# A change to a kernel

A Trainium2 kernel in Tile for eight cores. Each change is traced through the code before it is run; then its result is given, and at the end why.

## The inputs

From the reference program:

~~~python
D_MODEL = 1024
BATCH = 1
SEQ = 512
DEPTH = 2
CHUNK = 64
N_META = 16
N_HEADS_A = 8
HEAD_DIM = 64
D_A = N_HEADS_A * HEAD_DIM
N_IDX_HEADS = 8
IDX_DIM = HEAD_DIM
TOPK_MAX = 256
POOL_WINDOWS = (2, 4, 8, 16)
N_POOL_GROUPS = len(POOL_WINDOWS)
D_B = D_MODEL // 2
POOL_GROUP_DIM = D_B // N_POOL_GROUPS
Q_BLOCK = 128
ROPE_THETA = 10000.0
EPS = 1e-6
NEG_INF = -1e30
IN_WIDTHS = (D_A, HEAD_DIM, HEAD_DIM, D_A, D_B, D_B, N_IDX_HEADS * IDX_DIM, IDX_DIM, N_IDX_HEADS, 2 * D_MODEL)
D_IN = sum(IN_WIDTHS)
kernel_name = 'hybrid_dsa_pool_gated_block'
_drawn_inputs = setup_float32
def setup_float32(seed: int = 0) -> dict:
    key = jax.random.key(0)
    ks = jax.random.split(key, 12)
    def nrm(k, shape, scale):
        return scale * jax.random.normal(k, shape, jnp.float32)
    return {
        'x': nrm(ks[0], (BATCH, SEQ, D_MODEL), 1.0),
        'meta_tokens': nrm(ks[1], (N_META, D_MODEL), 1.0),
        'norm_gain': 1.0 + nrm(ks[2], (DEPTH, D_MODEL), 0.05),
        'w_in': nrm(ks[3], (DEPTH, D_MODEL, D_IN), D_MODEL ** -0.5),
        'q_norm_gain': 1.0 + nrm(ks[4], (DEPTH, HEAD_DIM), 0.05),
        'k_norm_gain': 1.0 + nrm(ks[5], (DEPTH, HEAD_DIM), 0.05),
        'pool_w': nrm(ks[6], (DEPTH, N_POOL_GROUPS, POOL_GROUP_DIM, POOL_GROUP_DIM), POOL_GROUP_DIM ** -0.5),
        'pool_b': nrm(ks[7], (DEPTH, D_B), 0.02),
        'pool_scale': 1.0 + nrm(ks[8], (DEPTH, D_B), 0.1),
        'w_branch_a': nrm(ks[9], (DEPTH, D_A, D_MODEL), D_A ** -0.5),
        'w_branch_b': nrm(ks[10], (DEPTH, D_B, D_MODEL), D_B ** -0.5),
        'w_out': nrm(ks[11], (DEPTH, D_MODEL, D_MODEL), D_MODEL ** -0.5),
    }
def setup_float32(seed=0):
    import zlib
    import numpy as np
    out = dict(_drawn_inputs(seed))
    spreads = {}
    factors = {'q_norm_gain': 8.0, 'k_norm_gain': 8.0, 'pool_b': 6.016}
    for name, (base, spread) in spreads.items():
        noise = np.random.default_rng([zlib.crc32(name.encode()), seed]).standard_normal(out[name].shape)
        drawn = base * np.exp(spread * noise) if base else spread * noise
        out[name] = jnp.asarray(drawn.astype(out[name].dtype))
    for name, factor in factors.items():
        out[name] = (out[name] * factor).astype(out[name].dtype)
    return out
def setup_inputs():
    return {k: jnp.asarray(v).astype(jnp.bfloat16) for k, v in setup_float32(0).items()}
~~~

## The kernel

This version passes the check below. Parts that the changes do not touch are left out, as marked.

~~~python
import ml_dtypes
import numpy as np
from concourse import mybir
import concourse.bass as bass
from concourse.dve_ops import TENSOR_TENSOR_REDUCE_ADD_MIN
BF = mybir.dt.bfloat16
F16 = mybir.dt.float16
F32 = mybir.dt.float32
F32R = mybir.dt.float32r
A = mybir.AluOpType
AF = mybir.ActivationFunctionType
GROUPS = [list(range(8))]
NT = 80
EPS = 1e-6
NR = 11
def input_shard_spec():
    return {"x": (None, ("core_a", "core_b", "hbm"), None)}
def _core_tables():
    inv = (1.0 / (np.float32(10000.0) ** (np.arange(0, 64, 2, dtype=np.float32) / np.float32(64)))).astype(np.float32)
    tab = np.zeros((8, 128, 160 + 264), np.float32)
    for c in range(8):
        pos = np.concatenate([16 + 64 * c + np.arange(64), np.arange(16)]).astype(np.float32)
        ang = (pos[:, None] * inv[None, :]).astype(np.float32)
        cos, sin = np.cos(ang).astype(np.float32).T, np.sin(ang).astype(np.float32).T
        tab[c, :, 0:80] = np.concatenate([cos, cos, cos, cos], 0)
        tab[c, :, 80:160] = np.concatenate([sin, sin, sin, sin], 0)
        for half in range(2):
            own = (64 * np.arange(8)[:, None] + 32 * half + np.arange(32)[None, :]).reshape(-1)
            order = (1, -1)[half]
            idx = np.concatenate([16 + own, 8 * half + np.arange(8)][::order])
            vis = np.concatenate([own // 64 <= c, np.ones(8, bool)][::order])
            tab[c, 64 * half : 64 * half + 64, 160:] = np.where(vis, -(idx * 1e-30), -1e30)[None, :]
    return tab.reshape(8 * 128, 424)
def _common_tables():
    ident = np.eye(128, dtype=np.float32)
    q = np.arange(128) % 64
    pair = (q[:, None] == q[None, :]).astype(np.float32)
    rot = np.zeros((128, 128), np.float32)
    for b in (0, 64):
        for d in range(32):
            rot[b + d + 32, b + d] = -1.0
            rot[b + d, b + d + 32] = 1.0
    rotd = np.zeros((128, 128), np.float32)
    rotd[0:64, 0:64] = rotd[0:64, 64:128] = rot[0:64, 0:64]
    sel_a, sel_b = pair.copy(), pair.copy()
    sel_a[64:], sel_b[:64] = 0.0, 0.0
    swd = np.zeros((128, 128), np.float32)
    swd[0:64] = sel_a[0:64][np.arange(64) ^ 32]
    return np.concatenate([ident, sel_a, rot, rotd, swd, sel_b], 1).astype(ml_dtypes.bfloat16)
def _pool_table():
    inv = np.zeros((4, 16), np.float32)
    for g, w in enumerate((2, 4, 8, 16)):
        inv[g] = w / np.minimum(np.arange(1, 17), w)
    return np.broadcast_to(inv.reshape(1, 64), (128, 64)).astype(np.float32)
def kernel(tc, ins, outs):
# ... lines 56 to 60 left out
    pid_sp = nc.sync.partition_id()
# ... lines 62 to 70 left out
    ):
        V, S, P, T = nc.vector, nc.scalar, nc.gpsimd, nc.tensor
        w_in = ins["w_in"]
        def pj(shape, dt=F32):
            return ppj.tile(shape, dt, name="pj", tag="pj")
        def lg(shape):
            return plg.tile(shape, F32, name="lg", tag="lg")
        xr = cst.tile([NT, 1024], BF, name="xr")
        nc.sync.dma_start(out=xr[0:64, :], in_=ins["x"][0])
        gb = cst.tile([128, 768], BF, name="gb")
        S.dma_start(out=gb[:], in_=gtab[:, :])
        nc.sync.dma_start(out=xr[64:80, :], in_=ins["meta_tokens"][:, :])
        sv0 = cst.tile([16, 128], BF, name="sv0")
        S.dma_start(out=sv0[:], in_=ins["norm_gain"].rearrange("l (k p) -> (l k) p", p=128))
        sg4 = cst.tile([4, 64], BF, name="sg4")
        def wsrc(l, a, b):
            return w_in[l].rearrange("(k p) n -> p k n", p=128)[:, :, a if b is None else slice(a, b)]
        W = [dict(), dict()]
        def load_w(l, key, gated=True):
            d = W[l]
            def dma(o, i):
                if gated:
                    P.memset(o[0:1, 0, 0:1], 0.0)
                nc.sync.dma_start(out=o, in_=i)
            if key == "I":
                t = wp.tile([128, 8, 584], BF, name="WI")
                dma(t[:, 0:4, :], wsrc(l, 2176, 2760)[:, 0:4, :])
                dma(t[:, 4:8, :], wsrc(l, 2176, 2760)[:, 4:8, :])
            elif key == "Q":
                t = wp.tile([128, 8, 640], BF, name="WQ")
                dma(t[:, :, 512:640], wsrc(l, 512, 640))
                dma(t[:, :, 0:512], wsrc(l, 0, 512))
            elif key == "U":
                t = wp.tile([128, 8, 512], BF, name="WU")
                dma(t[:], wsrc(l, 1152, 1664))
            elif key == "G":
                t = wp.tile([128, 8, 384], BF, name="WG")
                dma(t[:, :, 0:128], wsrc(l, bass.ds(pid_sp * 128 + (pid_sp >> 2) * 512 + 640, 128), None))
                dma(t[:, :, 128:384], wsrc(l, bass.ds(pid_sp * 256 + 2760, 256), None))
            elif key == "A":
                t = wp.tile([128, 4, 1024], BF, name="WA")
                dma(t[:], ins["w_branch_a"][l].rearrange("(k p) n -> p k n", p=128))
            elif key == "B":
                t = wp.tile([128, 4, 1024], BF, name="WB")
                dma(t[:], ins["w_branch_b"][l].rearrange("(k p) n -> p k n", p=128))
            elif key == "O":
                t = wp.tile([128, 8, 1024], BF, name="WO")
                for hf in range(2):
                    s = slice(512 * hf, 512 * hf + 512)
                    dma(t[:, :, s], ins["w_out"][l].rearrange("(k p) n -> p k n", p=128)[:, :, s])
            d[key] = t
        load_w(0, "I", False)
        ct = cst.tile([128, 424], F32, name="ct")
        nc.sync.dma_start(out=ct[:], in_=ctab[bass.ds(pid_sp * 128, 128), :])
        load_w(0, "Q", False)
        P.dma_start(out=sg4[0:2, :], in_=ins["q_norm_gain"][:, :])
        P.dma_start(out=sg4[2:4, :], in_=ins["k_norm_gain"][:, :])
        pw = cst.tile([128, 8, 128], BF, name="pw")
        psb_ = cst.tile([128, 8, 128], BF, name="psb")
        pb4 = cst.tile([4, 2, 128], BF, name="pb4")
        ps4 = cst.tile([4, 2, 128], BF, name="ps4")
        pws = cst.tile([128, 8, 128], F16, name="pws")
        pbs = cst.tile([4, 2, 128], F16, name="pbs")
        ind = cst.tile([4, 4, NT], F16, name="ind")
        invt = cst.tile([128, 64], F32, name="invt")
        onesr = cst.tile([128, 128], F32R, name="onesr")
        V.memset(onesr[:].bitcast(F32), 1.0 / 1024.0)
        blkr = cst.tile([128, 128], F32R, name="blkr")
# ... lines 139 to 141 left out
        ones1 = cst.tile([128, 1], F32, name="ones1")
        V.memset(ones1[:], 1.0)
        neg = cst.tile([128, 1], F32, name="neg")
        V.memset(neg[:], -1.0)
        mm = cst.tile([128, 16 * NR - 126], F32, name="mm")
        V.memset(mm[:], -1e29)
        epsc = cst.tile([128, 2], F32, name="epsc")
        V.memset(epsc[:, 0:1], EPS)
        V.memset(epsc[:, 1:2], float(np.log(0.125)))
        zer = cst.tile([128, 512], BF, name="zer")
        V.memset(zer[:], 0.0)
        def pe_busy(n):
            t = lg([128, 512])
            for _ in range(n):
                T.matmul(t[:], lhsT=zer[:, 0:128], rhs=zer[:], start=True, stop=True)
        pe_busy(7)
        def pe_fill(n):
            t = pj([128, 512])
            for _ in range(n):
                T.matmul(t[:], lhsT=zer[:, 0:128], rhs=zer[:], start=True, stop=True)
        QI = cst.tile([128, 4, 2, 64], F16, name="QI")
        U = cst.tile([128, 4, 112], F32, name="U")
        P.memset(U[:], 0.0)
        send = wk.tile([128, 128], F32, name="send")
        P.memset(send[64:128, 64:96], 0.0)
        idb, sel = gb[:, 0:128], (gb[:, 128:256], gb[:, 640:768])
        gf = cst.tile([128, 640], F32, name="gf")
# ... lines 169 to 172 left out
        id16 = cst.tile([128, 128], F16, name="id16")
        vec = cst.tile([128, 40], F32, name="vec")
# ... lines 175 to 184 left out
        xT = wk2.tile([128, 8, NT], F32, name="xT")
        g4 = cst.tile([64, 4], F32, name="g4")
        def small_vectors(step):
            if step == 1:
                ps = pj([128, 2, 4])
                T.matmul(ps[:, 0, :], lhsT=dup, rhs=g4[:], start=True, stop=True)
                T.matmul(ps[:, 1, :], lhsT=swd, rhs=g4[:], start=True, stop=True)
                V.tensor_copy(vec[:, 32:40].rearrange("p (i j l) -> p j i l", i=2, j=2), ps[:].rearrange("p j (i l) -> p j i l", i=2))
                return
            ps = pj([64, 4], BF)
            T.transpose(ps[:], sg4[:], idb[0:4, 0:4])
            V.tensor_copy(g4[:], ps[:])
        css = []
        def scaled_tables(l):
            cs = cst.tile([128, 4, NT], F32, name=f"cs{l}")
            for i in (1, 0):
                for j, tab in enumerate((cosT, sinT)):
                    col = 32 + 4 * i + 2 * j + l
                    P.tensor_scalar(out=cs[:, 2 * i + j, :], in0=tab, scalar1=vec[:, col : col + 1], scalar2=None, op0=A.mult)
            css.append(cs)
        def bc(ap, n):
            return ap.unsqueeze(1).broadcast_to([ap.shape[0], n, ap.shape[1]])
        def scale_pool(l):
            for g in range(4):
                a = psb_[:, 4 * l + g]
                if l == 0:
                    S.activation(out=a, in_=a, func=AF.Copy, scale=0.5 / (1 << g))
                else:
                    P.tensor_scalar(out=a, in0=a, scalar1=0.5 / (1 << g), scalar2=None, op0=A.mult)
        def scale_pool_w(l):
            s = slice(4 * l, 4 * l + 4)
            P.tensor_tensor(out=pws[:, s], in0=pw[:, s], in1=psb_[:, s], op=A.mult)
        halves = [slice(0, 4), slice(4, 8)]
        hp = [slice(0, 64), slice(64, 128)]
        def norm_half(hf, src, l, sq, xg):
            s = halves[hf]
            S.activation(out=sq[:, s, :], in_=src, func=AF.Square)
            V.tensor_tensor(out=xg[:, s, :], in0=src, in1=vec[:, 8 * l + 4 * hf : 8 * l + 4 * hf + 4].unsqueeze(2).broadcast_to([128, 4, NT]), op=A.mult)
        def norm_tiles():
            sq = wk.tile([128, 8, NT], F32R, name="sq", tag="LS")
            xg = wk.tile([128, 8, NT], F32, name="xg", tag="t25b")
            return sq, xg
        sq, xg = norm_tiles()
        for hf in range(2):
            norm_half(hf, xp[hf][:], 0, sq, xg)
        for l in range(2):
            last = l == 1
            Wl = W[l]
            nt = 64 if last else NT
# ... lines 234 to 237 left out
            rstd = wk.tile([128, NT], F32, name="rstd")
# ... lines 239 to 244 left out
            h32 = wk.tile([128, 8, NT], F32, name="h32", tag="t25a")
            hi = wk.tile([128, 8, NT], F16, name="hi")
            lo = wk.tile([128, 8, NT], F16, name="lo")
# ... lines 248 to 255 left out
            hio = wk.tile([128, 8, 64], F16, name="hio")
            P.tensor_copy(hio[:], hi[:, :, 0:64])
            def proj(out, lhs, n=NT, parts=(0, 1)):
                srcs = [(hi, lo)[i] for i in parts]
                tot = 8 * len(srcs)
                i = 0
                for src in srcs:
                    for k in range(8):
                        T.matmul(out, lhsT=lhs(k), rhs=src[:, k, 0:n], start=i == 0, stop=i == tot - 1)
                        i += 1
            def cols(Wt, a, n):
                return lambda k: Wt[:, k, a : a + n]
            rest = (0,)
            WI, WQ, WU, WG = Wl["I"], Wl["Q"], None, None
            KI = wk.tile([128, 8, 2, 64], F16, name="KI")
            KIr = KI[:].rearrange("p r j f -> p r (j f)")
            KIm = wk.tile([128, 2, 16], F16, name="KIm")
            hall = wk.tile([128, 8, 8, 64], F16, name="hall")
            RV = wk.tile([128, 9, 128], F32, name="RV")
            RV16 = RV[:].bitcast(F16)
            snd = wk.tile([128, 8, 3, nt], F16, name="snd")
            rcv = wk.tile([128, 8, 3, nt], F16, name="rcv")
            shared = [KIr, hall[:], RV[:, 1:9, :], rcv[:]]
            if last:
                ofull = wk.tile([128, 2, 8, 256], BF, name="ofull")
                shared += [ofull[:, 0, :, 0:128], ofull[:, 0, :, 128:256], ofull[:, 1]]
            with tc.collective(replica_groups=GROUPS, shared_outs=shared, sems=len(shared)) as cc:
                ps0 = pj([64, NT])
                proj(ps0[:], cols(WI, 512, 64))
                raw = wk.tile([64, NT], F32, name="rawi")
# ... lines 286 to 291 left out
                kr = wk.tile([128, 2, NT], F32, name="kr")
                V.tensor_tensor(out=kr[:, 0, :], in0=psk[:, 0, :], in1=cosT, op=A.mult)
                V.tensor_tensor(out=kr[:, 1, :], in0=psk[:, 1, :], in1=sinT, op=A.mult)
                ks = wk.tile([128, NT], F32, name="ks")
                V.tensor_tensor(out=ks[:], in0=kr[:, 0, :], in1=kr[:, 1, :], op=A.add)
                kir = wk.tile([128, 2, 64], F16, name="kir")
                P.tensor_copy(kir[:, 0, :], ks[:, 0:64])
# ... lines 299 to 305 left out
                if l == 0:
                    load_w(0, "U")
                    load_w(0, "G")
                    row = lambda nm: ins[nm].rearrange("l c -> (l c)").unsqueeze(0)
                    for o, i in (
                        (invt[:], itab[:, :]),
                        (pb4[:], ins["pool_b"].rearrange("l (g d) -> g l d", g=4)),
                        (ps4[:], ins["pool_scale"].rearrange("l (g d) -> g l d", g=4)),
                        (psb_[:].rearrange("p a b -> p (a b)"), row("pool_scale").broadcast_to([128, 1024])),
                        (pw[:].rearrange("p a b -> p (a b)"), None),
                    ):
                        P.memset(o[(slice(0, 1),) + (0,) * (len(o.shape) - 2) + (slice(0, 1),)], 0.0)
                        if i is None:
                            nc.sync.dma_start(out=pw[:], in_=ins["pool_w"].rearrange("l g c d -> c (l g) d"))
                        else:
                            nc.sync.dma_start(out=o, in_=i)
                else:
                    load_w(1, "U")
                    load_w(1, "G")
                WU, WG = Wl["U"], Wl["G"]
                qir = wk.tile([128, 4, 64], F32, name="qir")
                qt = wk.tile([128, 2, 4, 64], F32, name="qt")
                def q_half(g):
                    s = slice(2 * g, 2 * g + 2)
                    S.copy(out=qir[:, s, :], in_=psq[g][:, 0])
                    V.tensor_tensor(out=qt[:, 0, s, :], in0=qir[:, s, :], in1=bc(cosT[:, 0:64], 2), op=A.mult)
                def q_rot(g):
                    s = slice(2 * g, 2 * g + 2)
                    T.matmul(psq[g][:, 1].rearrange("p a b -> p (a b)"), lhsT=rot, rhs=qir[:, s, :].rearrange("p a b -> p (a b)"), start=True, stop=True, skip_group_check=True)
                    V.tensor_tensor(out=qt[:, 1, s, :], in0=psq[g][:, 1], in1=bc(sinT[:, 0:64], 2), op=A.mult)
                    V.tensor_tensor(out=qir[:, s, :], in0=qt[:, 0, s, :], in1=qt[:, 1, s, :], op=A.add)
                    S.copy(out=QI[:, s, 0, :], in_=qir[:, s, :])
                    S.copy(out=QI[0:64, s, 1, :], in_=QI[64:128, s, 0, :])
                    V.tensor_tensor(out=QI[64:128, s, 1, :], in0=qir[64:128, s, :], in1=QI[64:128, s, 0, :], op=A.subtract)
                    V.tensor_tensor(out=QI[64:128, s, 0, :], in0=qir[0:64, s, :], in1=QI[0:64, s, 0, :], op=A.subtract)
# ... lines 341 to 357 left out
                wrow = wk.tile([64, 8], F32, name="wrow")
                S.copy(out=wrow[:], in_=psw[:])
                if last:
                    xs = wk.tile([128, 512], F32, name="xs", tag="t25a")
                    xrow = [pj([64, 4, 128]) for _ in range(2)]
                    def xrows(hf):
                        for f in range(4):
                            T.transpose(xrow[hf][:, f, :], xT[:, 4 * hf + f, 0:64], ident)
# ... lines 366 to 369 left out
                wcol = wk.tile([128, 8], F32, name="wcol")
# ... lines 371 to 374 left out
                def score_mm(h):
# ... lines 376 to 381 left out
                    R = wk2.tile([128, 264], F32, name="R")
                    S.activation(out=R[:], in_=sp[:], func=AF.Relu)
                    c = h % 2
                    Sc = wk2.tile([128, 264], F32, name=f"Sc{c}")
# ... lines 386 to 392 left out
                rawk = wk.tile([64, NT], F32, name="rawk")
                vT = wk.tile([64, 16], F16, name="vT")
# ... lines 395 to 409 left out
                Sc = wk.tile([128, 264], F32, name="Sc")
# ... lines 411 to 415 left out
                qraw = wk.tile([128, 4, nt], F32, name="qraw")
                S.copy(out=qraw[:], in_=psq2[:, :, 0:nt])
                qsq = wk.tile([128, 4, nt], F32R, name="qsq")
# ... lines 419 to 424 left out
                ksq = wk.tile([128, NT], F32R, name="ksq")
                S.activation(out=ksq[:], in_=psk[:, 0, :], func=AF.Square)
                k2 = wk.tile([128, 4, NT], F32, name="k2")
# ... lines 428 to 434 left out
                krs = wk.tile([128, NT], F32, name="krs")
# ... lines 436 to 443 left out
                UW = wk.tile([128, 4, NT], F32, name="UW")
                for g in range(4):
                    S.activation(out=UW[:, g, :], in_=psu[:, g, :], func=AF.Copy, scale=float(2 << g))
                def gate_mm(ps, t, g):
                    for k in range(4 * g, 4 * g + 4):
                        T.matmul(ps[:], lhsT=WG[:, k, 128 * t : 128 * t + 128], rhs=hall[:, :, k, :], start=k == 0, stop=k == 7)
                def gate_tile(t):
                    ps = pj([128, 512])
                    gate_mm(ps, t, 0)
                    gate_mm(ps, t, 1)
                    return ps
                def sigmoid_steps(out, src, tmp):
                    return (
                        lambda: S.activation(out=tmp, in_=src, func=AF.Exp, scale=-1.0),
                        lambda: S.activation(out=tmp, in_=tmp, func=AF.Ln, bias=1.0),
                        lambda: S.activation(out=out, in_=tmp, func=AF.Exp, scale=-1.0),
                    )
                def sigmoid(out, src, tmp):
                    S.activation(out=tmp, in_=src, func=AF.Exp, scale=-1.0)
                    S.activation(out=tmp, in_=tmp, func=AF.Ln, bias=1.0)
                    S.activation(out=out, in_=tmp, func=AF.Exp, scale=-1.0)
                psx = pj([128, 512])
                psn, gmm = psx[:, 0 : 4 * nt].rearrange("p (a b) -> p a b", a=4), psx[:, 320:368].rearrange("p (a b) -> p a b", a=3)
                T.matmul(psn, lhsT=blkr[:], rhs=qsq[:], start=True, stop=True, skip_group_check=True)
                if not last:
                    for t in range(3):
                        for k in range(8):
                            T.matmul(gmm[:, t, :], lhsT=WG[:, k, 128 * t : 128 * t + 128], rhs=hi[:, k, 64:80], start=k == 0, stop=k == 7, skip_group_check=True)
                rq = wk.tile([128, 4, nt], F32, name="rq")
                S.activation(out=rq[:], in_=psn, func=AF.Ln, bias=epsc[:, 0:1])
                S.activation(out=rq[:], in_=rq[:], func=AF.Exp, scale=-0.5, bias=epsc[:, 1:2])
                if not last:
                    thm = wk.tile([128, 2, 3, 16], F32, name="thm")
                    S.copy(out=thm[:, 1, 0, :], in_=gmm[:, 0, :])
                    sigmoid(thm[:, 0], gmm, thm[:, 0])
                    scale_pool(0)
                gate0 = gate_tile(0)
                q1 = wk.tile([128, 2, 4, nt], F32, name="q1")
                hooks = {
                    1: lambda: V.tensor_tensor(out=q1[:, 0], in0=qraw[:], in1=bc(cs[:, 0, 0:nt], 4), op=A.mult),
                    2: lambda: V.tensor_tensor(out=k2[:, 0:2, :], in0=psk[:], in1=cs[:, 2:4, :], op=A.mult),
                    3: lambda: V.tensor_tensor(out=q1[:, 1], in0=psr[:], in1=bc(cs[:, 1, 0:nt], 4), op=A.mult),
                }
                LN = 8 * NR
                LO = 128 - LN
                sw = wk.tile([128, 264], F32, name="sw")
                m8 = wk.tile([128, LN], F32, name="m8")
                src = Sc
                for r in range(NR):
# ... lines 493 to 496 left out
                    if r < NR - 1:
                        V.match_replace(out=sw[:], in_to_replace=m, in_values=src, imm_value=-3e38)
                        src = sw[:]
                P.tensor_tensor(out=k2[:, 2, :], in0=k2[:, 0, :], in1=k2[:, 1, :], op=A.add)
                P.tensor_tensor(out=k2[:, 3, :], in0=k2[:, 2, :], in1=krs[:], op=A.mult)
                P.tensor_copy(send16[:, 0:64], k2[:, 3, 0:64])
# ... lines 503 to 507 left out
                qs = wk.tile([128, 4, nt], F32, name="qs")
                QH = wk.tile([128, 4, 2, 64], F16, name="QH")
                QHm = wk.tile([128, 4, 2, 16], F16, name="QHm")
                khm = wk.tile([128, 2, 16], F16, name="khm")
                P.tensor_copy(khm[:, 0, :], k2[:, 3, 64:80])
                P.tensor_tensor(out=khm[:, 1, :], in0=k2[:, 3, 64:80], in1=khm[:, 0, :], op=A.subtract)
                P.tensor_tensor(out=qs[:], in0=q1[:, 0], in1=q1[:, 1], op=A.add)
                P.tensor_tensor(out=qs[:], in0=qs[:], in1=rq[:], op=A.mult)
                def split_hi(X, c, copy=S.copy):
                    copy(out=X[:, :, 0, :], in_=qs[:, :, c])
                    copy(out=X[0:64, :, 1, :], in_=X[64:128, :, 0, :])
                def split_lo(X, c):
                    P.tensor_tensor(out=X[64:128, :, 1, :], in0=qs[64:128, :, c], in1=X[64:128, :, 0, :], op=A.subtract)
                    P.tensor_tensor(out=X[64:128, :, 0, :], in0=qs[0:64, :, c], in1=X[0:64, :, 0, :], op=A.subtract)
                split_hi(QH, slice(0, 64))
                split_lo(QH, slice(0, 64))
                AA = wk.tile([128, 13, 112], F32, name="AA")
                a1, a2, a3, a4 = AA[:, 0:4], AA[:, 4:7], AA[:, 8:10], AA[:, 12:13]
                asel = AA[:, 0:13:4]
                def pool_sums(part):
                    if part == 0:
                        P.tensor_copy(U[:, :, 32:48], RV16[:, bass.ds(pid_g, 1), 192:256].rearrange("p o (g t) -> p (o g) t", g=4))
                        P.tensor_tensor(out=a1[:, :, 1:112], in0=U[:, :, 1:112], in1=U[:, :, 0:111], op=A.add)
                        return
                    P.tensor_tensor(out=a2[:, :, 3:112], in0=a1[:, 1:4, 3:112], in1=a1[:, 1:4, 1:110], op=A.add)
                    P.tensor_tensor(out=a3[:, :, 7:112], in0=a2[:, 1:3, 7:112], in1=a2[:, 1:3, 3:108], op=A.add)
                    P.tensor_tensor(out=a4[:, :, 15:112], in0=a3[:, 1:2, 15:112], in1=a3[:, 1:2, 7:104], op=A.add)
                pooled = wk.tile([128, 4, nt], F16, name="pooled")
                def pool_diff():
                    P.tensor_tensor(out=pooled[:, :, 0:64], in0=asel[:, :, 48:112], in1=UW[:, :, 0:64], op=A.subtract)
                    if not last:
                        pmm = wk.tile([128, 4, 16], F32, name="pmm")
                        P.tensor_tensor(out=pmm[:], in0=asel[:, :, 16:32], in1=invc, op=A.mult)
                        P.tensor_tensor(out=pooled[:, :, 64:80], in0=pmm[:], in1=UW[:, :, 64:80], op=A.subtract)
                sga, sgb = rcv[:, 0:4, 0, :], rcv[:, 4:8, 0, :]
                def exchange_gates():
                    cc.remote_dma_broadcast_einops(rcv[:].rearrange("p r t f -> p r (t f)"), snd[:].rearrange("p r t f -> p r (t f)"), remote_sem=cc.sems[3], rearrange="R P S F -> S P R F")
                    cc.wait_inc(cc.sems[3], 16, acquire=[rcv[:]])
                    load_w(l, "O")
                    if l == 0:
                        for key in "IQ":
                            load_w(1, key)
                Vt = wk.tile([128, 5, 2, 64], F16, name="Vt")
                def v_tiles():
                    psv = pj([128, 5, 64])
                    for t in range(4):
                        for j in range(4):
                            T.matmul(psv[32 * j : 32 * j + 32, t, :], lhsT=RV16[0:64, 1 + 4 * (t % 2) + j, 128 + 32 * (t // 2) : 160 + 32 * (t // 2)], rhs=id16[0:64, 0:64], start=True, stop=True, tile_position=(0, 32 * j), skip_group_check=True)
                    T.matmul(psv[0:16, 4, :], lhsT=vT[0:64, :], rhs=id16[0:64, 0:64], start=True, stop=True, skip_group_check=True)
                    return psv
                def v_evac(psv):
                    S.copy(out=Vt[:, 0:4], in_=psv[:, 0:4, :].unsqueeze(2).broadcast_to([128, 4, 2, 64]))
                    S.copy(out=Vt[0:16, 4], in_=psv[0:16, 4, :].unsqueeze(1).broadcast_to([16, 2, 64]))
                Ls = {}
                def logits(p):
                    L = lg([128, 1024])
                    Ls[p] = L[:, 240:768]
                    for o, n, src in (
                        (240, 256, lambda j: RV16[:, 1:9, 64 * j : 64 * j + 32]),
                        (496, 16, lambda j: khm[:, j, :]),
                        (512, 256, lambda j: RV16[:, 1:9, 64 * j + 32 : 64 * j + 64]),
                    ):
                        for j in range(2):
                            T.matmul(L[:, o : o + n], lhsT=QH[:, p], rhs=src(j), start=j == 0, stop=j == 1, skip_group_check=True)
                if not last:
                    psv = v_tiles()
                gate1, gate2 = gate_tile(1), gate_tile(2)
                if last:
                    psv = v_tiles()
                logits(0)
                logits(1)
                graw = wk.tile([128, 8, 64], F32, name="graw")
                th0 = wk.tile([128, 8, 64], F32, name="th0")
                th1 = wk.tile([128, 8, 64], F32, name="th1")
                S.copy(out=graw[:].rearrange("p a b -> p (a b)"), in_=gate0[:])
                if not last:
                    v_evac(psv)
                for step in sigmoid_steps(th0[:], graw[:], th0[:]):
                    step()
                def merge_steps(t, ps):
                    return sigmoid_steps(snd[:, :, t, 0:64], ps[:].rearrange("p (r f) -> p r f", r=8), th1[:])
                def finish_gates():
                    pool_sums(0)
                    P.tensor_tensor(out=snd[:, :, 0, 0:64], in0=th0[:], in1=graw[:], op=A.mult)
                    if not last:
                        P.tensor_copy(snd[:, :, 1:3, 64:80], thm[:, 0, 1:3, :].unsqueeze(1).broadcast_to([128, 8, 2, 16]))
                        P.tensor_tensor(out=snd[:, :, 0, 64:80], in0=thm[:, 0, 0:1, :].broadcast_to([128, 8, 16]), in1=thm[:, 1, 0:1, :].broadcast_to([128, 8, 16]), op=A.mult)
                        split_hi(QHm, slice(64, 80), P.tensor_copy)
                        split_lo(QHm, slice(64, 80))
                    exchange_gates()
                    pool_sums(1)
                    pool_diff()
                    if not last:
                        scale_pool_w(0)
                        P.tensor_tensor(out=pbs[:], in0=pb4[:], in1=ps4[:], op=A.mult)
                        scaled_tables(1)
                        scale_pool(1)
                        scale_pool_w(1)
                for step in merge_steps(1, gate1):
                    step()
                if last:
                    v_evac(psv)
                sg2 = merge_steps(2, gate2)
                sg2[0]()
                sg2[1]()
                if last:
                    sg2[2]()
                    finish_gates()
                m8x = wk.tile([128, LN], F32, name="m8x")
                for hf in range(2):
                    V.tensor_copy(m8x[hp[hf], :], m8[hp[1 - hf], :])
                thr = wk.tile([128, 4], F32, name="thr")
                V.tensor_tensor(out=mm[:, 0 : LN - LO + 1], in0=m8[:, LO - 1 : LN], in1=m8x[:, LO - 1 : LN][:, ::-1], op=A.min)
                V.tensor_tensor(out=thr[:, 1:2], in0=m8[:, LN - 1 : LN], in1=m8x[:, LO - 1 : LO], op=A.is_gt)
                V.reduce_max(out=thr[:, 0:1], in_=mm[:], axis=mybir.AxisListType.X)
                if last:
                    po = pj([128, 3, 2, 64])
                    msc = po2 = pj([128, 512])
                    pf = po2[0:1, 128:129]
                else:
                    msc = pj([128, 512])
                    pf, pm_, pst = msc[0:1, 0:1], msc[:, 16:32], msc[0:16, 128:256]
                T.matmul(pf, lhsT=thr[:, 1:2], rhs=ones1[:], start=True, stop=True, skip_group_check=True)
                M = wk.tile([128, 528], BF, name="M")
                fl = wk.tile([1, 1], mybir.dt.int32, name="fl")
                def mask(flag=False):
                    for hf in range(2):
                        V.tensor_scalar(out=M[hp[hf], 264 * hf : 264 * hf + 264], in0=Sc[hp[hf], :], scalar1=thr[hp[hf], 0:1], scalar2=-1e30, op0=A.is_lt, op1=A.mult)
                    if flag:
                        V.tensor_copy(fl[:], pf)
                    V.tensor_copy(M[hp[1], 0:264], M[hp[0], 0:264])
                    V.tensor_copy(M[hp[0], 264:528], M[hp[1], 264:528])
                sts, Ps, dgs, PTs = {}, {}, {}, {}
                def ttr_op(p, Lm):
                    V.custom_op(TENSOR_TENSOR_REDUCE_ADD_MIN, out=Lm[:], in0=Ls[p], in1=M[:], s0=3e38, s1=neg[:], accum_out=sts[p][:, 0:1])
                def ttr(p):
                    sts[p] = st = wk.tile([128, 2], F32, name=f"st{p}")
                    Lm = wk.tile([128, 528], F32, name=f"Lm{p % 3}")
                    ttr_op(p, Lm)
                    Ps[p] = wk.tile([128, 528], F16, name=f"P{p}")
                    return lambda: S.activation(out=Ps[p][:], in_=Lm[:], func=AF.Exp, scale=-1.0, bias=st[:, 0:1], accum_out=st[:, 1:2]), Lm
# ... lines 649 to 651 left out
                with tc.If(nfl > 0):
                    g8 = wk.tile([128, 128], F32, name="g8")
                    g8x = wk.tile([128, 128], F32, name="g8x")
# ... lines 655 to 674 left out
                pom = po2[:, 128:256].rearrange("p (a b c) -> p a b c", a=4, b=2)
                def fill(n):
                    for _ in range(n):
                        T.matmul(po[:].rearrange("p a b c -> p (a b c)"), lhsT=zer[:, 0:128], rhs=zer[:, 0:384], start=True, stop=True, skip_group_check=True)
                if last:
                    fill(3)
                def normalize(out, tot):
                    V.reciprocal(out=tot, in_=tot)
                    V.tensor_scalar(out=out[:], in0=id16[:], scalar1=tot, scalar2=None, op0=A.mult)
                def diag(p):
                    dgs[p] = wk.tile([128, 128], F16, name=f"dg{p}")
                    normalize(dgs[p], sts[p][:, 1:2])
                PTm = wk.tile([16, 4, 2, 64], F16, name="PTm")
                pts = {}
                def sm_tr(p):
                    if p % 2 == 0:
                        pts[p // 2] = lg([128, 2, 512])
                    pt = pts[p // 2][:, p % 2]
                    for hf in range(2):
                        for i in range(2):
                            T.matmul(pt[:, 256 * hf + 128 * i : 256 * hf + 128 * i + 128], lhsT=Ps[p][:, 272 * hf + 128 * i : 272 * hf + 128 * i + 128], rhs=dgs[p][:], start=True, stop=True, skip_group_check=True)
                    PTs[p] = wk.tile([128, 4, 2, 64], F16, name=f"PT{p}")
                def sm_meta(g):
                    o = po2[0:16, 256:512]
                    for p in (2 * g, 2 * g + 1):
                        T.matmul(o[:, 128 * (p % 2) : 128 * (p % 2) + 128], lhsT=Ps[p][:, 256:272], rhs=dgs[p][:], start=True, stop=True, skip_group_check=True)
                    S.copy(out=PTm[:, 2 * g : 2 * g + 2].rearrange("p a b c -> p (a b c)"), in_=o)
                def sm_evac(p, eng, half=None):
                    pt, PT = pts[p // 2][:, p % 2], PTs[p][:].rearrange("p a b c -> p (a b c)")
                    if half is None:
                        eng(out=PT, in_=pt)
                    else:
                        eng(out=PT[:, 0:256], in_=pt[:, 0:256])
                        half(out=PT[:, 256:512], in_=pt[:, 256:512])
                def sm_pv(p):
                    o = po[:, p].rearrange("p a b -> p (a b)") if p < 3 else po2[:, 0:128]
                    for t in range(5):
                        r = slice(0, 16 if t == 4 else 128)
                        x = PTm[:, p] if t == 4 else PTs[p][:, t]
                        T.matmul(o, lhsT=Vt[r, t].rearrange("k a b -> k (a b)"), rhs=x.rearrange("k b c -> k (b c)"), start=t == 0, stop=t == 4, skip_group_check=True)
                vcopy = lambda out, in_: V.tensor_copy(out, in_)
                scopy = lambda out, in_: S.copy(out=out, in_=in_)
                z = wk.tile([128, 8, nt], F16, name="z")
                za2 = wk.tile([128, 8, nt], F16, name="za2")
                zb2 = wk.tile([128, 8, nt], F16, name="zb2")
                zb = wk.tile([128, 4, nt], F16, name="zb")
                def branch_mm(key, src, hf):
                    ps = pj([128, 4, nt])
                    for j in range(4):
                        f = 4 * hf + j
                        for k in range(4):
                            T.matmul(ps[:, j, :], lhsT=Wl[key][:, k, 128 * f : 128 * f + 128], rhs=src[:, k, :], start=k == 0, stop=k == 3)
                    return ps
                def branch_gate(key, ps, dst, hf):
                    o = (0 if key == "A" else 4) + 2 * hf
                    V.tensor_tensor(out=dst[:, halves[hf], :].rearrange("p (r j) f -> p r j f", j=2), in0=ps[:].rearrange("p (r j) f -> p r j f", j=2), in1=rcv[:, o : o + 2, 1:3, :], op=A.mult)
                def branch(key, src, dst, hf):
                    branch_gate(key, branch_mm(key, src, hf), dst, hf)
                def pool_mix():
                    T.matmul(psp if last else psp[:], lhsT=pbs[:, l, :], rhs=ind[:, :, 0:nt], start=True, stop=False, skip_group_check=True)
                    for g in range(4):
                        T.matmul(psp[:, g, :], lhsT=pws[:, 4 * l + g, :], rhs=pooled[:, g, :], start=False, stop=True, skip_group_check=True)
                za = wk.tile([128, 4, nt], F16, name="za")
                def gate_za(part):
                    for h in range(2):
                        r = hp[h]
                        if part == 0:
                            V.tensor_tensor(out=za[r, 0:3, 0:64], in0=po[r, :, h, :], in1=sga[r, 0:3, 0:64], op=A.mult)
                        elif part == 1:
                            V.tensor_tensor(out=za[r, 3, 0:64], in0=po2[r, 64 * h : 64 * h + 64], in1=sga[r, 3, 0:64], op=A.mult)
                        else:
                            V.tensor_tensor(out=za[r, :, 64:80], in0=pom[r, :, h, :], in1=sga[r, :, 64:80], op=A.mult)
                e0()
                if not last:
                    sg2[2]()
                    finish_gates()
                logits(2)
                e1, _ = ttr(1)
                e1()
                logits(3)
                e2, _ = ttr(2)
                e2()
                if last:
                    pool_mix()
                diag(0)
                e3, _ = ttr(3)
                if last:
                    V.tensor_tensor(out=zb[:], in0=psp, in1=sgb, op=A.mult)
                if not last:
                    for p in range(4):
                        for j in range(2):
                            T.matmul(msc[32 * p : 32 * p + 32, 16:32], lhsT=QHm[:, p], rhs=khm[:, j, :], start=j == 0, stop=j == 1, tile_position=(0, 32 * p), skip_group_check=True)
                e3()
                fill(1 if last else 3)
                diag(1)
                sm_tr(0)
                sm_tr(1)
                sm_meta(0)
                diag(2)
                diag(3)
                sm_evac(0, vcopy)
                sm_evac(1, scopy)
                sm_tr(2)
                sm_tr(3)
                sm_pv(0)
                sm_pv(1)
                sm_evac(2, vcopy)
                sm_evac(3, scopy)
                sm_meta(1)
                if last:
                    bps = [branch_mm("B", zb, 0)]
                else:
                    psp = pj([128, 4, nt])
                    pool_mix()
                    mst = wk.tile([128, 3], F32, name="mst")
                    V.reduce_max(out=mst[:, 0:1], in_=pm_, axis=mybir.AxisListType.X)
                    V.tensor_scalar(out=mst[:, 1:2], in0=mst[:, 0:1], scalar1=-1.0, scalar2=None, op0=A.mult)
                    V.tensor_tensor(out=zb[:], in0=psp[:], in1=sgb, op=A.mult)
                    Pm = wk.tile([128, 16], F16, name="Pm")
                    S.activation(out=Pm[:], in_=pm_, func=AF.Exp, bias=mst[:, 1:2], accum_out=mst[:, 2:3])
                    dm = wk.tile([128, 128], F16, name="dm")
                    normalize(dm, mst[:, 2:3])
# ... lines 797 to 799 left out
                gate_za(1)
                if last:
                    bps.append(branch_mm("B", zb, 1))
                else:
                    T.matmul(pst, lhsT=Pm[:], rhs=dm[:], start=True, stop=True, skip_group_check=True)
                    PmT = wk.tile([16, 4, 2, 16], F16, name="PmT")
                    S.copy(out=PmT[:].rearrange("p a b c -> p (a b c)"), in_=pst)
                    bps = [branch_mm("B", zb, 0)]
                    T.matmul(pom, lhsT=Vt[0:16, 4].rearrange("k a b -> k (a b)"), rhs=PmT[:], start=True, stop=True, skip_group_check=True)
                    gate_za(2)
                    bps.append(branch_mm("B", zb, 1))
                for hf in range(2):
                    branch_gate("B", bps[hf], zb2, hf)
                for hf in range(2):
                    branch("A", za, za2, hf)
                    V.tensor_tensor(out=z[:, halves[hf], :], in0=za2[:, halves[hf], :], in1=zb2[:, halves[hf], :], op=A.add)
                if not last:
                    xn = wk2.tile([128, 8, NT], F32, name="xT")
# ... lines 818 to 827 left out
                else:
                    ob = wk.tile([128, 2, 256], BF, name="ob")
# ... lines 830 to 845 left out
~~~

## The check

Each version is built for the chip and then run in the instruction-level simulator with its race detector on. The run must end, and the outputs must be finite and agree with the reference within bounds. A version can fail by a data race, a semaphore race, a deadlock, NaN or inf, wrong values, a read of memory that it has not written, or a refusal by the build. The simulator fills memory that was never written with NaN and refuses most reads of bytes that still belong to an earlier tile. Tile gives a tile its slot at its first write; tiles of one tag take their slots in the order in which the code first writes them, while other ready work may be reordered; a deadlock over slots is found when the kernel is built. The race detector takes semaphore waits and drains, with what follows from them, as order. Queue order serves between TensorE's matmuls and transposes, except in the row-tile case below; on another engine it does not order a compute instruction's write after an earlier compute instruction's read, whatever the distance. It also counts as data races, when nothing orders them, two engines on one PSUM bank and 32-partition quadrant, reads included; two matmuls from different row tiles of one tiling mode into one bank and quadrant; and two Pool instructions in which different Q7 cores both read or both write the same 16 partitions, the cores being counted from each operand's start partition. A wait on an engine's compute instruction covers its earlier compute instructions. Most reads of SBUF or PSUM bytes last written under another tensor's name are refused, padding included.

## Change 1, to the kernel above

~~~diff
--- before.py
+++ after.py
@@ -17,7 +17,7 @@
     return {"x": (None, ("core_a", "core_b", "hbm"), None)}
 def _core_tables():
     inv = (1.0 / (np.float32(10000.0) ** (np.arange(0, 64, 2, dtype=np.float32) / np.float32(64)))).astype(np.float32)
-    tab = np.zeros((8, 128, 160 + 264), np.float32)
+    tab = np.zeros((8, 128, 160 + 264 + 1), np.float32)
     for c in range(8):
         pos = np.concatenate([16 + 64 * c + np.arange(64), np.arange(16)]).astype(np.float32)
         ang = (pos[:, None] * inv[None, :]).astype(np.float32)
@@ -29,8 +29,9 @@
             order = (1, -1)[half]
             idx = np.concatenate([16 + own, 8 * half + np.arange(8)][::order])
             vis = np.concatenate([own // 64 <= c, np.ones(8, bool)][::order])
-            tab[c, 64 * half : 64 * half + 64, 160:] = np.where(vis, -(idx * 1e-30), -1e30)[None, :]
-    return tab.reshape(8 * 128, 424)
+            tab[c, 64 * half : 64 * half + 64, 160:424] = np.where(vis, -(idx * 1e-30), -1e30)[None, :]
+        tab[c, :, 424] = c >= 4
+    return tab.reshape(8 * 128, 425)
 def _common_tables():
     ident = np.eye(128, dtype=np.float32)
     q = np.arange(128) % 64
@@ -120,15 +121,15 @@
                     dma(t[:, :, s], ins["w_out"][l].rearrange("(k p) n -> p k n", p=128)[:, :, s])
             d[key] = t
         load_w(0, "I", False)
-        ct = cst.tile([128, 424], F32, name="ct")
+        ct = cst.tile([128, 425], F32, name="ct")
         nc.sync.dma_start(out=ct[:], in_=ctab[bass.ds(pid_sp * 128, 128), :])
         load_w(0, "Q", False)
         P.dma_start(out=sg4[0:2, :], in_=ins["q_norm_gain"][:, :])
         P.dma_start(out=sg4[2:4, :], in_=ins["k_norm_gain"][:, :])
         pw = cst.tile([128, 8, 128], BF, name="pw")
-        psb_ = cst.tile([128, 8, 128], BF, name="psb")
+        ps2 = cst.tile([128, 2], BF, name="ps2")
+        psc = cst.tile([128, 2], F32, name="psc")
         pb4 = cst.tile([4, 2, 128], BF, name="pb4")
-        ps4 = cst.tile([4, 2, 128], BF, name="ps4")
         pws = cst.tile([128, 8, 128], F16, name="pws")
         pbs = cst.tile([4, 2, 128], F16, name="pbs")
         ind = cst.tile([4, 4, NT], F16, name="ind")
@@ -206,14 +207,7 @@
             return ap.unsqueeze(1).broadcast_to([ap.shape[0], n, ap.shape[1]])
         def scale_pool(l):
             for g in range(4):
-                a = psb_[:, 4 * l + g]
-                if l == 0:
-                    S.activation(out=a, in_=a, func=AF.Copy, scale=0.5 / (1 << g))
-                else:
-                    P.tensor_scalar(out=a, in0=a, scalar1=0.5 / (1 << g), scalar2=None, op0=A.mult)
-        def scale_pool_w(l):
-            s = slice(4 * l, 4 * l + 4)
-            P.tensor_tensor(out=pws[:, s], in0=pw[:, s], in1=psb_[:, s], op=A.mult)
+                S.activation(out=pws[:, 4 * l + g], in_=pw[:, 4 * l + g], func=AF.Copy, scale=0.5 / (1 << g))
         halves = [slice(0, 4), slice(4, 8)]
         hp = [slice(0, 64), slice(64, 128)]
         def norm_half(hf, src, l, sq, xg):
@@ -306,12 +300,10 @@
                 if l == 0:
                     load_w(0, "U")
                     load_w(0, "G")
-                    row = lambda nm: ins[nm].rearrange("l c -> (l c)").unsqueeze(0)
                     for o, i in (
                         (invt[:], itab[:, :]),
                         (pb4[:], ins["pool_b"].rearrange("l (g d) -> g l d", g=4)),
-                        (ps4[:], ins["pool_scale"].rearrange("l (g d) -> g l d", g=4)),
-                        (psb_[:].rearrange("p a b -> p (a b)"), row("pool_scale").broadcast_to([128, 1024])),
+                        (ps2[:], ins["pool_scale"][:, bass.ds((pid_sp & 3) * 128, 128)].rearrange("l c -> c l")),
                         (pw[:].rearrange("p a b -> p (a b)"), None),
                     ):
                         P.memset(o[(slice(0, 1),) + (0,) * (len(o.shape) - 2) + (slice(0, 1),)], 0.0)
@@ -474,9 +466,9 @@
                 S.activation(out=rq[:], in_=rq[:], func=AF.Exp, scale=-0.5, bias=epsc[:, 1:2])
                 if not last:
                     thm = wk.tile([128, 2, 3, 16], F32, name="thm")
-                    S.copy(out=thm[:, 1, 0, :], in_=gmm[:, 0, :])
                     sigmoid(thm[:, 0], gmm, thm[:, 0])
                     scale_pool(0)
+                    S.activation(out=thm[:, 1, 0, :], in_=gmm[:, 0, :], func=AF.Copy, scale=psc[:, l : l + 1])
                 gate0 = gate_tile(0)
                 q1 = wk.tile([128, 2, 4, nt], F32, name="q1")
                 hooks = {
@@ -511,6 +503,10 @@
                 khm = wk.tile([128, 2, 16], F16, name="khm")
                 P.tensor_copy(khm[:, 0, :], k2[:, 3, 64:80])
                 P.tensor_tensor(out=khm[:, 1, :], in0=k2[:, 3, 64:80], in1=khm[:, 0, :], op=A.subtract)
+                if not last:
+                    P.tensor_copy(pbs[:], pb4[:])
+                    P.tensor_scalar(out=psc[:], in0=ps2[:], scalar1=-1.0, scalar2=ct[:, 424:425], op0=A.add, op1=A.mult)
+                    P.tensor_scalar(out=psc[:], in0=psc[:], scalar1=1.0, scalar2=None, op0=A.add)
                 P.tensor_tensor(out=qs[:], in0=q1[:, 0], in1=q1[:, 1], op=A.add)
                 P.tensor_tensor(out=qs[:], in0=qs[:], in1=rq[:], op=A.mult)
                 def split_hi(X, c, copy=S.copy):
@@ -556,8 +552,8 @@
                     T.matmul(psv[0:16, 4, :], lhsT=vT[0:64, :], rhs=id16[0:64, 0:64], start=True, stop=True, skip_group_check=True)
                     return psv
                 def v_evac(psv):
-                    S.copy(out=Vt[:, 0:4], in_=psv[:, 0:4, :].unsqueeze(2).broadcast_to([128, 4, 2, 64]))
-                    S.copy(out=Vt[0:16, 4], in_=psv[0:16, 4, :].unsqueeze(1).broadcast_to([16, 2, 64]))
+                    V.tensor_copy(out=Vt[:, 0:4], in_=psv[:, 0:4, :].unsqueeze(2).broadcast_to([128, 4, 2, 64]))
+                    V.tensor_copy(out=Vt[0:16, 4], in_=psv[0:16, 4, :].unsqueeze(1).broadcast_to([16, 2, 64]))
                 Ls = {}
                 def logits(p):
                     L = lg([128, 1024])
@@ -569,20 +565,18 @@
                     ):
                         for j in range(2):
                             T.matmul(L[:, o : o + n], lhsT=QH[:, p], rhs=src(j), start=j == 0, stop=j == 1, skip_group_check=True)
+                gate1 = gate_tile(1)
                 if not last:
                     psv = v_tiles()
-                gate1, gate2 = gate_tile(1), gate_tile(2)
+                gate2 = gate_tile(2)
                 if last:
                     psv = v_tiles()
                 logits(0)
-                logits(1)
                 graw = wk.tile([128, 8, 64], F32, name="graw")
                 th0 = wk.tile([128, 8, 64], F32, name="th0")
                 th1 = wk.tile([128, 8, 64], F32, name="th1")
-                S.copy(out=graw[:].rearrange("p a b -> p (a b)"), in_=gate0[:])
-                if not last:
-                    v_evac(psv)
-                for step in sigmoid_steps(th0[:], graw[:], th0[:]):
+                S.activation(out=graw[:].rearrange("p a b -> p (a b)"), in_=gate0[:], func=AF.Copy, scale=psc[:, l : l + 1])
+                for step in sigmoid_steps(th0[:], gate0[:].rearrange("p (r f) -> p r f", r=8), th0[:]):
                     step()
                 def merge_steps(t, ps):
                     return sigmoid_steps(snd[:, :, t, 0:64], ps[:].rearrange("p (r f) -> p r f", r=8), th1[:])
@@ -598,15 +592,9 @@
                     pool_sums(1)
                     pool_diff()
                     if not last:
-                        scale_pool_w(0)
-                        P.tensor_tensor(out=pbs[:], in0=pb4[:], in1=ps4[:], op=A.mult)
                         scaled_tables(1)
-                        scale_pool(1)
-                        scale_pool_w(1)
                 for step in merge_steps(1, gate1):
                     step()
-                if last:
-                    v_evac(psv)
                 sg2 = merge_steps(2, gate2)
                 sg2[0]()
                 sg2[1]()
@@ -628,6 +616,7 @@
                     msc = pj([128, 512])
                     pf, pm_, pst = msc[0:1, 0:1], msc[:, 16:32], msc[0:16, 128:256]
                 T.matmul(pf, lhsT=thr[:, 1:2], rhs=ones1[:], start=True, stop=True, skip_group_check=True)
+                logits(1)
                 M = wk.tile([128, 528], BF, name="M")
                 fl = wk.tile([1, 1], mybir.dt.int32, name="fl")
                 def mask(flag=False):
@@ -687,9 +676,7 @@
                 PTm = wk.tile([16, 4, 2, 64], F16, name="PTm")
                 pts = {}
                 def sm_tr(p):
-                    if p % 2 == 0:
-                        pts[p // 2] = lg([128, 2, 512])
-                    pt = pts[p // 2][:, p % 2]
+                    pts[p] = pt = lg([128, 512])
                     for hf in range(2):
                         for i in range(2):
                             T.matmul(pt[:, 256 * hf + 128 * i : 256 * hf + 128 * i + 128], lhsT=Ps[p][:, 272 * hf + 128 * i : 272 * hf + 128 * i + 128], rhs=dgs[p][:], start=True, stop=True, skip_group_check=True)
@@ -700,7 +687,7 @@
                         T.matmul(o[:, 128 * (p % 2) : 128 * (p % 2) + 128], lhsT=Ps[p][:, 256:272], rhs=dgs[p][:], start=True, stop=True, skip_group_check=True)
                     S.copy(out=PTm[:, 2 * g : 2 * g + 2].rearrange("p a b c -> p (a b c)"), in_=o)
                 def sm_evac(p, eng, half=None):
-                    pt, PT = pts[p // 2][:, p % 2], PTs[p][:].rearrange("p a b c -> p (a b c)")
+                    pt, PT = pts[p], PTs[p][:].rearrange("p a b c -> p (a b c)")
                     if half is None:
                         eng(out=PT, in_=pt)
                     else:
@@ -750,6 +737,7 @@
                     finish_gates()
                 logits(2)
                 e1, _ = ttr(1)
+                v_evac(psv)
                 e1()
                 logits(3)
                 e2, _ = ttr(2)
@@ -766,21 +754,22 @@
                             T.matmul(msc[32 * p : 32 * p + 32, 16:32], lhsT=QHm[:, p], rhs=khm[:, j, :], start=j == 0, stop=j == 1, tile_position=(0, 32 * p), skip_group_check=True)
                 e3()
                 fill(1 if last else 3)
+                sm_tr(0)
                 diag(1)
-                sm_tr(0)
+                sm_evac(0, vcopy)
                 sm_tr(1)
                 sm_meta(0)
                 diag(2)
+                sm_evac(1, scopy)
                 diag(3)
-                sm_evac(0, vcopy)
-                sm_evac(1, scopy)
                 sm_tr(2)
+                sm_evac(2, vcopy)
                 sm_tr(3)
+                sm_meta(1)
+                sm_evac(3, scopy)
                 sm_pv(0)
                 sm_pv(1)
-                sm_evac(2, vcopy)
-                sm_evac(3, scopy)
-                sm_meta(1)
+                fill(1)
                 if last:
                     bps = [branch_mm("B", zb, 0)]
                 else:
@@ -804,6 +793,7 @@
                     T.matmul(pst, lhsT=Pm[:], rhs=dm[:], start=True, stop=True, skip_group_check=True)
                     PmT = wk.tile([16, 4, 2, 16], F16, name="PmT")
                     S.copy(out=PmT[:].rearrange("p a b c -> p (a b c)"), in_=pst)
+                    scale_pool(1)
                     bps = [branch_mm("B", zb, 0)]
                     T.matmul(pom, lhsT=Vt[0:16, 4].rearrange("k a b -> k (a b)"), rhs=PmT[:], start=True, stop=True, skip_group_check=True)
                     gate_za(2)
~~~

### Trace

1. Hunks, in order.
 - `_core_tables`: the table widens from 424 to 425 columns, and column 424 is `c >= 4`.
 - `ct` becomes [128, 425].
 - `psb_` and `ps4` go. `ps2` [128,2] BF and `psc` [128,2] F32 arrive in `cst`.
 - `scale_pool` now writes `pws` from `pw` on ACT. `scale_pool_w` goes.
 - The layer-0 loads drop two and add `ps2`.
 - The `thm[:, 1, 0, :]` copy gains `scale=psc[:, l : l + 1]`.
 - After `khm`, in layer 0 only, Pool writes `pbs` and `psc`.
 - `v_evac` moves to VectorE and to after `ttr(1)`.
 - `gate1` precedes `v_tiles`. `logits(1)` moves after the `pf` matmul.
 - `graw` is scaled by `psc`, and the sigmoid reads `gate0`.
 - `finish_gates` loses its pool scaling.
 - `sm_tr` takes one `lg([128, 512])` per pair.
 - The evacuations are reordered, and a `fill(1)` comes after `sm_pv(1)`.
 - `scale_pool(1)` follows the `PmT` copy.

2. Table. The bias slice `160:424` is 264 columns, as before. Column 424 is 0.0 for cores 0 to 3 and 1.0 for cores 4 to 7. The reshape to (1024, 425) matches `ct` and the row slice `pid_sp * 128`. The left-out `ctab` declaration is unchanged by the diff, and its shape cannot be read from the printed lines. `ct` grows by 4 bytes per partition and the removed tiles are larger, so space is no concern.

3. Is the new scale algebraically right? Gate columns start at `pid*128 + (pid>>2)*512 + 640`. Core 0 gets 640, which is branch A's gate. Core 4 gets 512 + 512 + 640 = 1664, which is branch B's gate. Core 7 gets 2048. Pool group g therefore belongs to core 4+g, and `(pid_sp & 3) * 128` picks its `pool_scale` block. `psc = (ps2 - 1) * flag + 1` gives 1 on cores 0 to 3 and `pool_scale` on cores 4 to 7. Bias and weights drop the factor together (`pbs` copies `pb4`, `pws` is `pw * 0.5/(1<<g)`), and `zb = psp * sgb` restores it. The values agree if `psc` is ready.

4. `ps2` load. The destination is [128, 2] and the source view is `l c -> c l`, also 128 by 2. The index tuple of the dummy memset is `(0:1, 0:1)`, which is legal. The last source dim is strided, so there are 256 two-byte descriptors, far below 65,535 per engine. The Trainium skill's DMA page calls this slow and does not call it illegal.

5. Who writes `psc` before its first read? The name is new, and no diff hunk adds a write in any left-out region. The writes are `P.tensor_scalar(out=psc[:], in0=ps2[:], ...)` and the second one in place, both under `if not last:` after `P.tensor_tensor(out=khm[:, 1, :], ...)`. The reads are `S.activation(out=thm[:, 1, 0, :], ..., scale=psc[:, l : l + 1])` and the `graw` activation.

6. Program order in trip l = 0: the `psx` matmuls; `rq`; then, since `not last`, `sigmoid(thm[:, 0], ...)`, `scale_pool(0)` and the `thm[:, 1, 0, :]` activation reading `psc[:, 0:1]`; then `gate_tile(0)`, `q1`, the `hooks` dictionary and the `NR = 11` match rounds; `k2`; `khm`; and only then the two writes of `psc`. The activation is called directly and is not one of the `hooks` lambdas, so nothing defers it. Dependencies follow traced order, which makes the later Pool write a write-after-read and never this read's producer. The first read finds a tile that nothing has written, and no slot has been given to it, since a slot comes with the first write. This happens on all eight cores, on every schedule.

7. The other `psc` reads. The `graw` activation at l = 0 follows the writes, so it is ordered. At l = 1 column 1 was written in layer 0. Only the `thm` read is early.

8. `pws` and `pbs`. `scale_pool(0)` reads `pw`, loaded earlier in layer 0. `scale_pool(1)` writes slices 4 to 7 before layer 1's `pool_mix`. `pbs` is copied before layer 0's `pool_mix`. All of these are written before use.

9. Does `V.tensor_copy(out=..., in_=...)` from PSUM suit VectorE? It has one PSUM input and an SBUF fp16 output, which is allowed. `Vt` is filled before `sm_pv(0)`.

10. `pj` tag. `psv` now lives until after `ttr(1)`. In layer 0 `msc` follows gate0, gate1, `psv` and gate2; gate0 and gate1 are released by ACT steps that come before it. The pool's `bufs` line is left out, so the count cannot be completed, but no cycle shows.

11. `lg` tag. With two slots: L0, L1, L2 after `ttr(0)`, L3 after `ttr(1)`, then pt0 after `ttr(2)` and pt1 after `ttr(3)`. pt2 needs `sm_evac(0)`, issued before it, and pt3 needs `sm_evac(1)`, also before it. Even two slots carry this order.

12. `fill(1)` after `sm_pv(1)`. `fill` multiplies `zer` by `zer` with `start=True` into `po[:]`, 384 columns. `sm_pv(0)` and `sm_pv(1)` have just written `po[:, 0]` and `po[:, 1]`, columns 0 to 255. TensorE runs matmuls in order, and by the PSUM page of the Trainium skill a first matmul overwrites its elements. Pairs 0 and 1 become zero before `gate_za` multiplies `po` by `sga`; the unconditional calls that would follow are partly left out, but printed `gate_za(1)` comes later and part 0 is defined to read `po[r, :, h, :]`. In the old order the fill preceded every `sm_pv`. This is a second real fault, giving wrong attention outputs.

13. Ranking. The early read of `psc` comes first, in layer 0's gate section, before any logits, and is certain. The zeroing of `po` would give finite wrong values only in a run that got past it. The expected failure is a read of never-written memory, whether flagged while the kernel is traced or when the simulator executes the ACT instruction.

Verdict before the run: it reads memory that it has not written, or goes out of bounds (chance of passing: 2 in 100).

### Result

The version read memory that it had not written, or went out of bounds.

~~~text
concourse.bass_interp.WorkerFailure: Worker process crashed during simulation: 1 (exit code 1), 2 (exit code 1), 3 (exit code 1), 4 (exit code 1), 5 (exit code 1), 6 (exit code 1), 7 (exit code 1), 8 (exit code 1)
Worker 1 raised RuntimeError: Attempt to read data for sbuf tensor psc_139 (id: 15) accessed memory that's uninitialized
(The other workers' errors are in this exception's `raised`, and on stderr.)
~~~

## Trying a fix

Step 6 found it: `psc_139` in the message is `psc`, which the `thm[:, 1, 0, :]` activation reads on all eight workers before Pool writes it. The writes must precede `thm`. Step 12's `fill(1)`, which zeroes pairs 0 and 1 of `po`, must precede `sm_pv(0)`.

~~~diff
--- before.py
+++ after.py
@@ -466,4 +466,6 @@
                 S.activation(out=rq[:], in_=rq[:], func=AF.Exp, scale=-0.5, bias=epsc[:, 1:2])
                 if not last:
+                    P.tensor_scalar(out=psc[:], in0=ps2[:], scalar1=-1.0, scalar2=ct[:, 424:425], op0=A.add, op1=A.mult)
+                    P.tensor_scalar(out=psc[:], in0=psc[:], scalar1=1.0, scalar2=None, op0=A.add)
                     thm = wk.tile([128, 2, 3, 16], F32, name="thm")
                     sigmoid(thm[:, 0], gmm, thm[:, 0])
@@ -506,6 +508,4 @@
                 if not last:
                     P.tensor_copy(pbs[:], pb4[:])
-                    P.tensor_scalar(out=psc[:], in0=ps2[:], scalar1=-1.0, scalar2=ct[:, 424:425], op0=A.add, op1=A.mult)
-                    P.tensor_scalar(out=psc[:], in0=psc[:], scalar1=1.0, scalar2=None, op0=A.add)
                 P.tensor_tensor(out=qs[:], in0=q1[:, 0], in1=q1[:, 1], op=A.add)
                 P.tensor_tensor(out=qs[:], in0=qs[:], in1=rq[:], op=A.mult)
@@ -768,7 +768,7 @@
                 sm_meta(1)
                 sm_evac(3, scopy)
+                fill(1)
                 sm_pv(0)
                 sm_pv(1)
-                fill(1)
                 if last:
                     bps = [branch_mm("B", zb, 0)]
~~~

Both Pool writes of `psc` now come before its first reader, and both need only `ps2` and `ct`, loaded earlier, so the dependency runs from write to read. With `fill(1)` ahead of `sm_pv(0)`, the pair products survive until `gate_za`. No tile or slot is added. The remaining risk is a fault that the early stop hid, likely in the moved evacuations or in left-out lines; it weighs less than the evidence for a pass. Chance of passing: 82 in 100.

The patched version passed the check.

The pass confirms that writing `psc` ahead of `thm` cures the early read; the patched version was not run on a chip. That order for `psc` could also be had by moving the activation behind the writes. For `fill(1)`, "must precede" is too strict: it could also be dropped. No run tested the `fill` hunk alone, so its fault rests on the code. The patch gives up only the late place of the two Pool writes and of that filler.

## Why change 1 failed

The deciding rule, no read before a write, is the check's own; a dependency follows the order in which the code issues accesses, so a later write cannot feed an earlier read. Before the change a plain `S.copy` filled this part of `thm` and needed no scale tile. For `po`, the PSUM page of the Trainium skill has a first matmul overwrite its elements; before the change every printed call of `fill` stood before `sm_pv(0)`. A chip would be harmed too: the activation would scale the meta gate by whatever bytes stood there (not run).

The trace in hindsight. The forecast before the first run was right, by the right cause: steps 5 and 6 decided it, on printed lines. Step 12's second fault did not show, since the failing run stopped before it. The patched version does not have it, because `fill(1)` now stands before `sm_pv(0)`. Steps 10 and 11 rested on left-out pool sizes, and step 12 in part on the left-out lines around `gate_za`. The patched version keeps the `psv`, `logits(1)` and `sm_tr` order and was built, so no deadlock over those slots arises there.

To carry over. When a scale tile is computed in the kernel and used as an operand at several places, find the earliest use in program order and check that the first write of that tile is issued before it. When a filler matmul moves, check that the PSUM columns it overwrites hold no result still to be read.
